# A change to a kernel

A Trainium2 kernel in raw Bass. Each change is traced through the code before it is run; then its result is given, and at the end why.

## The inputs

From the reference program:

~~~python
D_MODEL = 1024
BATCH = 1
SEQ = 1024
DEPTH = 1
D_MIX = D_MODEL
D_SGU = D_MIX // 2
SGU_GROUPS = 4
SGU_GROUP_DIM = D_SGU // SGU_GROUPS
CHUNK = 128
N_HEADS = 8
HEAD_DIM = (D_MIX - D_SGU) // N_HEADS
N_KV_HEADS = 2
GQA_GROUP = N_HEADS // N_KV_HEADS
ROT_DIM = HEAD_DIM // 4
ROPE_THETA = 500000.0
IDX_HEADS = 8
IDX_DIM = 64
TOPK_MAX = 256
Q_BLOCK = 128
D_FF = 4 * D_MODEL
EPS = 1e-6
COL_SIZES = (D_SGU, D_SGU,
             N_HEADS * HEAD_DIM,
             N_KV_HEADS * HEAD_DIM,
             N_KV_HEADS * HEAD_DIM,
             IDX_HEADS * IDX_DIM,
             IDX_DIM,
             IDX_HEADS)
D_IN = sum(COL_SIZES)
_first_inputs = first_inputs
_narrow_inputs = first_inputs
RWKV_WIDTH = D_MODEL // 2
RWKV_HEAD = 64
RWKV_HEADS = RWKV_WIDTH // RWKV_HEAD
DECAY_LORA = 64
AAA_LORA = 64
GATE_LORA = 128
LNX_EPS = 64e-5
DECAY_SCALE = math.exp(-0.5)
SSM_WIDTH = D_MODEL // 2
SSM_GROUP = 16
SSM_GROUPS = SSM_WIDTH // SSM_GROUP
SSM_STATE = 64
def setup_inputs(seed=0):
    out = dict(first_inputs(seed))
    for name, value in second_inputs(seed + 1).items():
        if name != "x":
            out[name + "_2"] = value
    return out
def setup_inputs(seed=0):
    import zlib
    import numpy as np
    out = dict(_drawn_inputs(seed))
    spreads = {}
    factors = {}
    for name, (base, spread) in spreads.items():
        noise = np.random.default_rng([zlib.crc32(name.encode()), seed]).standard_normal(out[name].shape)
        drawn = base * np.exp(spread * noise) if base else spread * noise
        out[name] = __import__('jax').numpy.asarray(drawn.astype(out[name].dtype))
    for name, factor in factors.items():
        out[name] = (out[name] * factor).astype(out[name].dtype)
    return out
~~~

## The kernel

This version passes the check below. Parts that the changes do not touch are left out, as marked.

~~~python
from contextlib import ExitStack, nullcontext
import numpy as np
import concourse.bass as bass
from concourse import mybir
P = 128
S = 1024
D = 1024
HALF = 512
KT = D // P
NT = S // P
D_SGU = 512
HEADS = 8
# ... lines 13 to 70 left out
class Core:
# ... lines 72 to 104 left out
    def sbuf(self, ctx, name, shape, dt=F32):
        n = self.names[name] = self.names.get(name, 0) + 1
# ... lines 107 to 114 left out
    def pair(self, ctx, name, shape):
        return [self.sbuf(ctx, name + part, shape, F32R)[:] for part in ("_high", "_low")]
# ... lines 117 to 145 left out
    def wait(self, n=None):
# ... lines 147 to 150 left out
def split(dve, chain, x, high, low):
# ... lines 152 to 154 left out
    return dve.tensor_tensor(out=low, in0=x, in1=high.bitcast(F32), op=ALU.subtract)
def round_tile(act, K, k, x, high):
    act.activation(high[:, k, :], x[:, k, :], ACT.Copy).then_inc(K.tile_high.sem, 1)
def rest_of_tile(dve, K, high0, k, x, high, low):
    dve.wait_ge(K.tile_high.sem, high0 + k + 1)
    dve.tensor_tensor(out=low[:, k, :], in0=x[:, k, :], in1=high[:, k, :].bitcast(F32), op=ALU.subtract) \
# ... lines 161 to 169 left out
def rms_norm(nc, K, ctx, src, tiles, out, gain, bias=None, add=None, size=None, eps="eps",
             side=None, store=None):
# ... lines 172 to 277 left out
def opening(nc, K, x, of, cos, sin, room, w_val):
# ... lines 279 to 281 left out
    with ExitStack() as ctx:
# ... lines 283 to 285 left out
        part, row, sq = room[:, 0, :], room[0:1, 1, :], room[:, 2:4, :]
# ... lines 287 to 297 left out
        _, after = K.turn_of_ring()
# ... lines 299 to 308 left out
        with nc.Block(no_gpsimd_drain=True) as block:
            @block.sync
            def _(sp):
# ... lines 312 to 314 left out
                for half in range(2):
                    tiles = slice(4 * half, 4 * half + 4)
# ... lines 317 to 327 left out
            def _(pe):
# ... lines 329 to 352 left out
                for t in range(KT):
                    mm = pe.matmul(psum[:, 6, t:t + 1], part[:, t * P:(t + 1) * P], K.const("ones")[:, 0:1],
# ... lines 355 to 368 left out
            def _(dve):
                c = Chain(dve, K.dve_done)
                def add_slab(i):
                    s = by_dve[i]
                    k, to = s % KT, part if s < KT else second
# ... lines 374 to 397 left out
                reduce_angle(dve, c, sin[:], turns, angle, 0.0)
# ... lines 399 to 419 left out
            def _(act):
# ... lines 421 to 439 left out
                act.activation(cos[:], sin[:], ACT.Abs).then_inc(K.act_done.sem, 1)
                act.wait_ge(K.act_done.sem, act0 + 2)
                act.activation(cos[:], cos[:], ACT.Sin, scale=-1.0, bias=quarter[:]).then_inc(K.act_done.sem, 1)
                act.activation(sin[:], sin[:], ACT.Sin).then_inc(K.act_done.sem, 1)
# ... lines 444 to 454 left out
PARTNER = [i + 8 if i % 16 < 8 else i - 8 for i in range(32)]
SCORED = [7, 6, 5, 4, 3, 2]
# ... lines 457 to 464 left out
GROUPS = ((0, 1, 2), (3, 4), (5, 6, 7))
LAST_ROTATED = (8, 9)
TURN = 16
# ... lines 468 to 473 left out
def rotate_and_score(nc, K, x, parts, rot, cos, sin, packed, partner, score, val, w_idx, w_val, bits):
# ... lines 475 to 479 left out
    ahead, after = K.turn_of_ring()
    assert ahead
    steps = [(b, h) for b in SCORED for h in range(HEADS)]
    wide = HEADS * len([b for b in SCORED if b >= 4])
    pairs_by_tile = [sum(n for (t, _), n in PAIRS_BEFORE.items() if t == tile) for tile in range(N)]
    assert 2 * sum(pairs_by_tile) == len(steps)
    with ExitStack() as ctx:
# ... lines 487 to 489 left out
        group_of = {t: g for g, tiles in enumerate(GROUPS) for t in tiles}
# ... lines 491 to 495 left out
        (rows_packed, swapped, times_sin, times_cos, rotated, scores_ready, relu_done, score_added, causal_done) = (
            K.flag(n).sem for n in ("rot_rows_packed", "rot_swapped", "rot_times_sin", "rot_times_cos", "rotated",
# ... lines 498 to 506 left out
        def first_bank(i):
            return 4 + 2 * (i % 2) if i < wide else 4 + i % 4
        def dots(i):
            n = (steps[i][0] + 1) * P
            return two(first_bank(i))[:, 0:n] if i < wide else psum[:, first_bank(i), 0:n]
        def relu(i):
            n = (steps[i][0] + 1) * P
            return rot[:, N - 2 + i % 2, 0:n] if i < wide else rot[:, N - 1, i % 2 * HALF:i % 2 * HALF + n]
        with nc.Block(no_gpsimd_drain=True) as block:
# ... lines 516 to 547 left out
            def _(pe):
                def score_pair(p):
                    if p in (0, 2):
                        wait_unpacked(pe, len(GROUPS[0]) if p == 0 else QI + 4)
                    if p:
                        pe.wait_ge(relu_done, 2 * p if 2 * p <= wide else 2 * p - 2)
                    for i in (2 * p, 2 * p + 1):
                        b, h = steps[i]
                        rows, n = slice((h % 2) * HD, (h % 2 + 1) * HD), (b + 1) * P
# ... lines 557 to 571 left out
                for t in range(N):
# ... lines 573 to 575 left out
                    for k in range(KT):
                        for _ in range(PAIRS_BEFORE.get((t, k), 0)):
                            score_pair(p)
                            p += 1
                        if t == 0:
                            pe.wait_ge(K.tile_split.sem, tile0 + k + 1)
                        at = slice(k * P, (k + 1) * P)
                        for m, (w, v) in enumerate(((w_high, high), (w_high, low), (w_low, high))):
                            for h in range(2):
                                mm = pe.matmul(psum[:, 2 * (t % 2) + h, :], w[:, t % 2, at],
                                               v[:, k, h * HALF:(h + 1) * HALF], start=(k == 0 and m == 0),
                                               stop=(k == KT - 1 and m == 2))
                    mm.then_inc(K.slab_used.sem, 1)
                pe.wait_ge(relu_done, len(steps))
                K.stay_busy(pe, 4, 5)
            @block.scalar
            def _(act):
                def round_w(t):
                    act.wait_ge(K.slab_loaded[t % RING].sem, loaded0[t % RING] + 16 * (t // RING + 1))
                    act.activation(w_high[:, t % 2, :], K.ring[:, t % RING, :], ACT.Copy).then_inc(K.slab_high.sem, 1)
                def make_relu(i):
                    act.wait_ge(scores_ready, i + 1)
                    if i == 0:
                        act.wait_ge(mod_added.sem, mod_added.n + FIRST_BY_RING)
                    elif i == wide:
                        act.wait_ge(score_added, i)
                    elif i >= 2:
                        act.wait_ge(score_added, i - 1)
                    act.activation(relu(i), dots(i), ACT.Relu, scale=HD ** -0.5).then_inc(relu_done, 1)
                round_w(0)
                for k in range(KT):
                    round_tile(act, K, k, x, high)
                round_w(1)
                i = 0
                for t in range(N):
                    for _ in range(2 * pairs_by_tile[t]):
                        make_relu(i)
                        i += 1
                    wait_used(act, t)
                    if t >= N - 2:
                        act.wait_ge(score_added, 2 * sum(pairs_by_tile[:t + 1]))
                    act.activation(rot[:, t, :], two(2 * (t % 2)), ACT.Copy).then_inc(K.acc_free.sem, 1)
                    if t + 2 < N:
                        round_w(t + 2)
            @block.gpsimd
            def _(pool):
                def pack(t):
                    at = 2 * TURN * GROUPS[group_of[t]].index(t)
                    pool.wait_ge(K.acc_free.sem, kept0 + t + 1)
                    if at == 0 and t:
                        wait_unpacked(pool, t)
                    for h in range(2):
                        pool.dma_start(packed[at + h * TURN:at + (h + 1) * TURN, :], rot[h * HD:h * HD + TURN, t, :]) \
                            .then_inc(rows_packed, 16)
                def unpack(g):
                    pool.wait_ge(rotated, g + 1)
                    for n, t in enumerate(GROUPS[g]):
                        for h in range(2):
                            at = 2 * TURN * n + h * TURN
                            pool.dma_start(rot[h * HD:h * HD + TURN, t, :], packed[at:at + TURN, :]).then_inc(unpacked.sem, 16)
                def mask_own(b, fill, wait_for):
                    if wait_for:
                        pool.wait_ge(score_added, wait_for)
                    own = score[:, score_at(b) + b * P:score_at(b + 1)]
                    pool.affine_select(out=own, in_=own, pattern=[[-1, P]], compare_op=ALU.is_ge, fill=fill,
                                       base=0, channel_multiplier=1).then_inc(causal_done, 1)
                for bit in range(31):
                    pool.memset(bits[:, 0, bit:bit + 1], (2 << bit) - 1)
                    pool.memset(bits[:, 1, bit:bit + 1], 1 << bit)
                for g, tiles in enumerate(GROUPS):
                    for t in tiles:
                        pack(t)
                    unpack(g)
                pool.memset(score[:, 0:score_at(2)], 0.0).then_inc(causal_done, 1)
                pool.wait_ge(causal_done, 1)
                for b in (0, 1):
                    mask_own(b, AWAY, 0)
                for a, b in enumerate(SCORED):
                    mask_own(b, FAR, HEADS * (a + 1))
                pool.wait_ge(causal_done, 3 + len(SCORED))
            @block.vector
            def _(dve):
                def split_w(t):
# ... lines 659 to 675 stand in the diff
                    dve.tensor_scalar(w_idx[:, n, :], psum[:, 4 + n % 4, P:P + HEADS], HEADS ** -0.5, None,
                                      op0=ALU.mult).then_inc(values_copied.sem, 1)
                def add_mod(q):
                    n, k = divmod(q, KT)
                    if q < FIRST_BY_RING:
                        slab = slots[q % 4]
                        dve.wait_ge(landed[q % 4].sem, landed0[q % 4] + 16 * (q // 4 + 1))
                    else:
                        m = q - FIRST_BY_RING
                        slab = K.ring[:, 2 + m % 2, :]
                        dve.wait_ge(K.slab_loaded[2 + m % 2].sem, loaded0[2 + m % 2] + 16 * (2 + m // 2 + 1))
                    to, weight = x[:, n, :], K.silu_c[:, k:k + 1]
                    if k == 0:
                        ins = dve.tensor_scalar(to, slab, weight, None, op0=ALU.mult)
                    else:
                        dve.wait_ge(mod_added.sem, mod_added.n + q)
                        ins = dve.scalar_tensor_tensor(out=to, in0=slab, scalar=weight, in1=to, op0=ALU.mult,
                                                       op1=ALU.add)
                    ins.then_inc(mod_added.sem, 1)
                def add_head(i):
                    b, h = steps[i]
                    n = (b + 1) * P
                    to, w = score[:, score_at(b):score_at(b) + n], w_idx[:, b, h:h + 1]
                    dve.wait_ge(relu_done, i + 1)
                    if h == 0:
                        if i == 0:
                            dve.wait_ge(mod_added.sem, mod_added.n + FIRST_BY_RING)
                        ins = dve.tensor_scalar(to, relu(i), w, None, op0=ALU.mult)
                    else:
                        dve.wait_ge(score_added, i)
                        ins = dve.scalar_tensor_tensor(out=to, in0=relu(i), scalar=w, in1=to, op0=ALU.mult, op1=ALU.add)
                    ins.then_inc(score_added, 1)
                split_w(0)
                for k in range(KT):
                    rest_of_tile(dve, K, xhigh0, k, x, high, low)
                    copy_values(k)
                split_w(1)
                dve.wait_ge(K.tile_split.sem, tile0 + KT)
                i = j = 0
                for t in range(N):
                    many = 2 * pairs_by_tile[t]
                    if 1 <= t and t + 1 < N:
                        split_w(t + 1)
                    adds = MOD_ADDED_IN[t] if t < len(MOD_ADDED_IN) else 0
                    for n in range(4):
                        for _ in range(adds // 4 + (n < adds % 4)):
                            add_mod(j)
                            j += 1
# ... lines 724 to 731 stand in the diff
    K.acc_free.n += N
    K.tile_high.n += KT
    for f, many in ((mod_added, LATER), (unpacked, 32 * (N - len(LAST_ROTATED))), (values_made, NT),
                    (values_copied, NT)) + tuple((f, 16 * FIRST_BY_RING // 4) for f in landed):
        f.n += many
    K.tile_split.n += KT
    for t in range(N):
        K.slab_loaded[t % RING].n += 16
    for q in range(FIRST_BY_RING, LATER):
        K.slab_loaded[2 + q % 2].n += 16
GATED_SQUARES, GATED_SUM = (0, 1, 4), 0
def select_and_gate(nc, K, parts, merged, score, bits, rot, found, cos, sin, packed):
    high, low = parts
    zu = merged[:, 0:4, :]
    TILES = len(SCORED)
    NARROW, FOLDS = TILES - 1, 3
    UNFOLDED = (0, 10, 11, 12, 13, 14, 15, 20, 21, 22, 26, 29)
    folded = [i for i in range(31) if i not in UNFOLDED]
    LEFT = (SCORED[NARROW] + 1) * P >> (FOLDS - 1)
    ours, theirs = slice(SIGNED, TILES), slice(0, SIGNED)
    slabs = 2 * RING
    ahead, after = K.turn_of_ring()
    assert ahead
    with ExitStack() as ctx:
        def ints(name, shape):
            return K.sbuf(ctx, name, shape, I32)
        K.sbuf(ctx, "room_of_h_high", [P, 4, S])
        zv = K.sbuf(ctx, "gate_tokens", [P, NT, D_SGU])
        K.sbuf(ctx, "room_of_h_low", [P, 4, S])
        w_high = K.sbuf(ctx, "weight_high", [P, 2, KT * P], F32R)
        w_low = K.sbuf(ctx, "weight_low", [P, 2, KT * P], F32R)
        power = K.sbuf(ctx, "minus_half", [P, 1])
        above = K.sbuf(ctx, "above", [P, 2, S], mybir.dt.uint8)
        signs = K.sbuf(ctx, "signs", [P, SIGNED, S], mybir.dt.bfloat16)
        count = K.sbuf(ctx, "count", [P, TILES])
        below = K.sbuf(ctx, "below_zero", [P, TILES])
        most, side, grow = (K.sbuf(ctx, n, [P, SIGNED]) for n in ("most_less", "side", "to_next"))
        take, sign, test, top = (ints(n, [P, TILES]) for n in ("bit_taken", "sign_bits", "test_bits", "top_bit"))
        step = ints("step_bits", [P, 31, TILES])
        w = K.sbuf(ctx, "w_spatial", [P, 4, P])
        bias = K.sbuf(ctx, "b_spatial", [P, 4, P])
        ms = K.sbuf(ctx, "mean_squares", [P, NT, 4])
        marks = K.sbuf(ctx, "marks", [P, (SCORED[NARROW] + 1) * P])[:]
        partner = K.sbuf(ctx, "rot_partners", [P, S])
        mixed = [rot[:, 2 + m // 2, m % 2 * HALF:(m % 2 + 1) * HALF] for m in range(4)] * 2
        mixed[6:8] = [merged[:, 4, m * HALF:(m + 1) * HALF] for m in range(2)]
        gated_squares = [rot[:, o, :] for o in GATED_SQUARES]
        gated_squared = K.sq_ready
        scrap = mixed[0]
        used0, loaded0, load0 = K.slab_used.n, [f.n for f in K.slab_loaded], K.load_done.n
        pool0, pe0 = K.pool_done.n, K.pe_done.n
        mod_made = K.shared_flag("mod_added")
        (slab_rounded, slab_split, token_ready, token_gelued, gate_gelued, squared, mean_made, power_set, inverted, normed, mask_made,
         mix_ready, mix_biased, test_made, signs_counted, narrow_folded, rows_packed, rotated) = (K.flag(n).sem for n in (
             "gate_slab_rounded", "gate_slab_split", "token_ready", "token_gelued", "gate_gelued", "gate_squared", "gate_mean",
             "minus_half_set", "gate_inverted", "gate_normed", "gate_mask_made", "mix_ready", "mix_biased", "test_made",
             "signs_counted", "narrow_folded", "last_rot_rows_packed", "last_rows_rotated"))
        unpacked, turned_rows = K.shared_flag("rot_last_unpacked"), slice(0, 2 * TURN * len(LAST_ROTATED))
        def half_of(t, part):
            return part[:, t // 2, (t % 2) * HALF:(t % 2 + 1) * HALF]
        with nc.Block(no_gpsimd_drain=True) as block:
            @block.sync
            def _(sp):
                sp.dma_start(w[:], K.dram["w_spatial"]).then_inc(K.load_done.sem, 16)
                sp.dma_start(bias[:], K.dram["b_spatial"].broadcast_to([P, 4, P])).then_inc(K.load_done.sem, 16)
                sp.wait_ge(K.shared_flag("rot_unpacked").sem, K.shared_flag("rot_unpacked").n)
                for n, t in enumerate(LAST_ROTATED):
                    for h in range(2):
                        at, of = (2 * n + h) * TURN, h * HD
                        sp.dma_start(packed[at:at + TURN, :], rot[of:of + TURN, t, :]).then_inc(rows_packed, 16)
                        for u in range(2):
                            sp.dma_start(partner[at + 8 * u:at + 8 * u + 8, :], rot[of + 8 - 8 * u:of + 16 - 8 * u, t, :]) \
                                .then_inc(rows_packed, 16)
                for s in range(RING, slabs):
                    sp.wait_ge(K.slab_used.sem, used0 + s + 1)
                    sp.dma_start(K.ring[:, s % RING, :], K.dram["w_u"][s - RING]) \
                        .then_inc(K.slab_loaded[s % RING].sem, 16)
                prefetch(sp, K, after, used0, slabs)
                sp.wait_ge(rotated, 3)
                for n, t in enumerate(LAST_ROTATED):
                    for h in range(2):
                        at = (2 * n + h) * TURN
                        sp.dma_start(rot[h * HD:h * HD + TURN, t, :], packed[at:at + TURN, :]).then_inc(unpacked.sem, 16)
            @block.tensor
            def _(pe):
                def tokens(n, k, first, last):
                    slot, cols, at = k // 2, slice(k % 2 * D_SGU, (k % 2 + 1) * D_SGU), slice(n * P, (n + 1) * P)
# ... lines 819 to 840 left out
                def gate(t):
# ... lines 842 to 848 left out
                    for k in range(4):
                        at = slice(k * P, (k + 1) * P)
# ... lines 851 to 897 left out
            def _(act):
# ... lines 899 to 939 left out
                for i in range(31):
                    count_signs(i)
                    for n in GELUS.get(i, ()):
# ... lines 943 to 953 left out
            def _(pool):
# ... lines 955 to 964 left out
                def rest_of_slab(slot):
                    pool.wait_ge(slab_rounded, slot + 1)
                    pool.tensor_tensor(out=w_low[:, slot, :], in0=K.ring[:, slot, :], in1=w_high[:, slot, :].bitcast(F32),
                                       op=ALU.subtract).then_inc(slab_split, 1)
                def rest_of_half(t):
                    pool.wait_ge(slab_rounded, 2 + t + 1)
                    pool.tensor_tensor(out=half_of(t, w_low), in0=K.ring[:, t, 0:HALF], in1=half_of(t, w_high).bitcast(F32),
                                       op=ALU.subtract).then_inc(slab_split, 1)
# ... lines 973 to 988 left out
                def rotate_last(part):
                    rows, other = packed[turned_rows, :], partner[turned_rows, :]
                    if part == 0:
                        pool.wait_ge(rows_packed, 6 * 16 * len(LAST_ROTATED))
                        ins = pool.tensor_tensor(out=rows, in0=rows, in1=cos[turned_rows, :], op=ALU.mult)
                    elif part == 1:
                        ins = pool.tensor_tensor(out=other, in0=other, in1=sin[turned_rows, :], op=ALU.mult)
                    else:
                        pool.wait_ge(rotated, 2)
                        ins = pool.tensor_tensor(out=rows, in0=rows, in1=other, op=ALU.subtract)
                    ins.then_inc(rotated, 1)
# ... lines 1000 to 1009 left out
                for i in range(31):
# ... lines 1011 to 1022 left out
                    for n in SCALED.get(i, ()):
                        scale(n)
                    for t in REST.get(i, ()):
                        rest_of_half(t)
                    for m in GATED.get(i, ()):
# ... lines 1028 to 1032 left out
            def _(dve):
# ... lines 1034 to 1100 left out
                wide = [P, 31, TILES]
                c(dve.tensor_tensor(out=step[:], in0=bits[:, 0, :].unsqueeze(2).broadcast_to(wide),
                                    in1=sign[:].unsqueeze(1).broadcast_to(wide), op=ALU.bitwise_and))
                c(dve.tensor_tensor(out=step[:], in0=step[:], in1=bits[:, 1, :].unsqueeze(2).broadcast_to(wide),
# ... lines 1105 to 1108 left out
                for i in range(31):
# ... lines 1110 to 1113 left out
                    for m in BIASED.get(i, ()):
# ... lines 1115 to 1151 left out
def attend(nc, K, rot, val, never, found, out, gated):
# ... lines 1153 to 1170 left out
    with ExitStack() as ctx:
# ... lines 1172 to 1220 left out
        for i in range(len(steps)):
            masked_first.append(max([bank_user.get(bank, -1) + 1 for bank in logit_banks(i)]))
# ... lines 1223 to 1228 left out
        with nc.Block(no_gpsimd_drain=True) as block:
# ... lines 1230 to 1254 left out
            def _(pe):
                def logits(p):
# ... lines 1257 to 1259 left out
                    for lo in range(0, n, HALF):
                        w = min(HALF, n - lo)
                        for i in pair:
# ... lines 1263 to 1265 left out
                            rows = slice((u % 2) * HD, (u % 2 + 1) * HD)
# ... lines 1267 to 1282 left out
                def values(a, part):
                    b = order[a]
                    if part == 0:
# ... lines 1286 to 1290 left out
                    for k in range(part * (b + 1) // 4, (part + 1) * (b + 1) // 4):
# ... lines 1292 to 1295 left out
                    if part == 3:
# ... lines 1297 to 1318 left out
                for p in range(pairs + 5):
# ... lines 1320 to 1329 left out
                    if p == pairs + 1:
                        for part in range(4):
                            values(NT - 1, part)
# ... lines 1333 to 1386 left out
            def _(dve):
# ... lines 1388 to 1390 left out
                def select(j, part):
                    s, n = never[:, score_at(SCORED[j]):score_at(SCORED[j] + 1)], (SCORED[j] + 1) * P
                    found_j, same, at = found[:, j:j + 1].bitcast(F32), equal[:, 0:n], rank[:, 0:n]
                    if part == 0:
                        c(dve.tensor_scalar(above[:, 0:n], s, found_j, None, op0=ALU.is_gt, op1=ALU.add,
                                            accum_out=count[:]))
                    if part == 1:
                        c(dve.tensor_scalar(same, s, found_j, AWAY, op0=ALU.not_equal, op1=ALU.mult))
                    if part == 2:
                        c(dve.tensor_scalar(need[:], count[:], -AWAY, AWAY * TOPK, op0=ALU.mult, op1=ALU.add))
                        c(dve.tensor_tensor_scan(at, away[:].broadcast_to([P, n]), same, 0.0, ALU.add, ALU.subtract))
                    if part == 3:
                        c(dve.scalar_tensor_tensor(out=same, in0=at, scalar=need[:], in1=same, op0=ALU.subtract,
                                                   op1=ALU.min))
                    if part == 4:
# ... lines 1406 to 1468 left out
def mix_and_ffn(nc, K, x_twin, room_twin, hid_twin, weights, x_from, w_up, w_down, gain, bias, first, x_dram, kept, out=None, shared_block=None):
# ... lines 1470 to 1472 left out
    ahead, after = K.turn_of_ring()
    assert ahead
    halves = (slice(0, HALF), slice(HALF, S))
# ... lines 1476 to 1481 left out
    def tiles(buf, i, n=1):
# ... lines 1483 to 1513 left out
    for n, (what, _) in enumerate(steps):
        w_landed.append((w_landed[n - 3] if n >= 3 else 0) + 16 * W_LOADS[what])
        tiles_by.append((tiles_by[-1] if n else 0) + (2 if what == "p65" else 1) * OUTS)
        w_adds_by.append((w_adds_by[-1] if n else 0) + {"p65": 2, "p7": 1, "p3": 1}.get(what, 0))
    made = [0]
    with ExitStack() as ctx:
# ... lines 1520 to 1536 left out
        def term(buf, plain_buf, i):
            low = slice((8 * i + 4) * HALF, (8 * i + 8) * HALF)
# ... lines 1539 to 1580 left out
        h11_relu, relu_done = relus_done, Share(relus_done, PAIRS)
# ... lines 1582 to 1643 left out
        def next_w(n):
            at = slice(n * KT * P, (n + 1) * KT * P)
            return pair_high[:, 0:4 * HALF][:, at], pair_high[:, 4 * HALF:8 * HALF][:, at]
        ahead_of_next = [next_w(n) for n in range(2)] if first else None
        with nc.Block(no_gpsimd_drain=True) if shared_block is None else nullcontext(shared_block) as block:
            @block.sync
            def _(sp):
# ... lines 1651 to 1687 left out
                def load_w(n):
# ... lines 1689 to 1704 left out
                    elif what == "p65":
                        at = slice((u % 2) * HALF, (u % 2 + 1) * HALF)
# ... lines 1707 to 1810 left out
            def _(pe):
                def sum_of(bank, of, begins=True, ends=True):
                    return pe.matmul(psum[:, bank, :], ones, of, start=begins, stop=ends)
                def mix(half, t, inside=None):
# ... lines 1815 to 1818 left out
                    for k in range(KT):
                        if t == 0:
                            wait(pe, pair_split, half * KT + k + 1)
                        at = slice(k * P, (k + 1) * P)
# ... lines 1823 to 2334 left out
            def _(dve):
                def rest(high, low, of):
                    return dve.tensor_tensor(out=low, in0=of, in1=plain(high), op=ALU.subtract)
# ... lines 2338 to 2405 left out
                def rest_of_first_h(k):
# ... lines 2407 to 2409 left out
                    if bias is None:
                        ins = dve.tensor_tensor(out=low, in0=of, in1=high, op=ALU.subtract)
                    else:
                        ins = dve.scalar_tensor_tensor(out=low, in0=of, scalar=bias(k), in1=high, op0=ALU.add, op1=ALU.subtract)
# ... lines 2414 to 2416 left out
                def wide(at):
                    return at.rearrange("p (t f) -> p t f", f=HALF)
                def make_term(of, a, b, sign=None):
                    if sign is None:
                        ins = dve.tensor_tensor(out=wide(of[2]), in0=a, in1=b, op=ALU.subtract)
                    else:
                        ins = dve.scalar_tensor_tensor(out=wide(of[2]), in0=a, scalar=-1.0, in1=b, op0=ALU.mult, op1=ALU.subtract)
# ... lines 2424 to 2454 left out
                def hidden_terms(i):
# ... lines 2456 to 2460 left out
                    dve.tensor_tensor(out=slots[:, 0:2, :], in0=slots[:, 3:5, :],
                                      in1=h12[i % 2].rearrange("p (s f) -> p s f", s=1).to_broadcast([P, 2, HALF]),
                                      op=ALU.subtract).then_inc(t_hid.sem, 1)
                    wait(dve, t_hid, 3 * i + 1)
                    dve.scalar_tensor_tensor(out=tiles(of, 2), in0=tiles(of, 1), scalar=-1.0, in1=tiles(of, 3), op0=ALU.mult,
                                             op1=ALU.subtract).then_inc(t_hid.sem, 1)
                    wait(dve, t_hid, 3 * i + 2)
                    wait(dve, h21_made, i + 1)
                    dve.scalar_tensor_tensor(out=tiles(of, 5), in0=tiles(of, 2), scalar=-1.0, in1=tiles(of, 6), op0=ALU.mult,
                                             op1=ALU.subtract).then_inc(t_hid.sem, 1)
# ... lines 2471 to 2504 left out
                def add_second(h, t, count):
                    add_scaled(h, t, output_of(h, t), 40, count, tmp_down, root_o_down, ALU.add if t < OUTS else ALU.subtract)
# ... lines 2507 to 2554 left out
                for m in range(PAIRS + 1):
# ... lines 2556 to 2572 left out
                    if m == 10:
# ... lines 2574 to 2580 left out
                        make_term(t2, wide(t1[2]), quarter(1, 1), -1.0)
                    if m == 11:
                        wait(dve, t_made, 2)
                        make_term(t4, wide(t2[2]), quarter(0, 1), -1.0)
                        wait(dve, t_rounded, 1)
                        dve.tensor_tensor(out=wide(b22[1]), in0=quarter(1, 1), in1=plain(wide(b22[0])), op=ALU.subtract) \
# ... lines 2587 to 2617 left out
                for n in range(STEPS):
# ... lines 2619 to 2627 left out
                    if n == 40:
                        for t in range(OUTS):
# ... lines 2630 to 2632 left out
                            else:
                                add_output(residual(1, OUTS + t), residual(1, OUTS + t), OUTS + t, ALU.subtract)
# ... lines 2635 to 2651 left out
                    if not first and 42 <= n < 46:
                        wait(dve, c_added, OUTS + n - 42 + 1)
                        add_early(1, OUTS + n - 42, tiles(y21, n - 42), 2 * OUTS + n - 42 + 1, ALU.subtract)
# ... lines 2655 to 2706 left out
                else:
                    for t in range(OUTS):
                        wait(dve, tile_ended, tiles_by[STEPS - 2] + t + 1)
                        add_output(residual(0, OUTS + t), residual(0, OUTS + t), t, ALU.subtract)
# ... lines 2711 to 2751 left out
def shift_and_features(nc, K, h, parts, parts_dram, decay_dram, gate_dram, mag, s5_dram, w_ahead, block):
# ... lines 2753 to 2762 left out
    ahead, after = K.turn_of_ring()
# ... lines 2764 to 2779 left out
    ACT_EVENTS += ["dt", "sin", "cos", "half", "exp_small"]
# ... lines 2781 to 2783 left out
    with ExitStack() as ctx:
# ... lines 2785 to 2795 left out
        M, B = SSM_TILES, BLOCK
        dt, are, small, em, theta, turns, cos, sin, half, t0, t1, nr, ar, ai, rden, cr, ci = (
# ... lines 2798 to 2819 left out
        def lag_rows(g, s):
            at = ((g + s) % 2) * HD
            return slice(at, at + 16)
        def lag_columns(s):
            at = s // 2 % 4 * P
            return slice(at, at + P)
# ... lines 2826 to 2829 left out
        def wide(x, n):
# ... lines 2831 to 2836 left out
        def of_heads(odd):
            return slice(odd * HD, (odd + 1) * HD)
# ... lines 2839 to 2845 left out
        def at(g):
            return slice(g * HALF, (g + 1) * HALF)
# ... lines 2848 to 2861 left out
        with nullcontext():
            @block.vector
            def _(dve):
# ... lines 2865 to 2879 left out
                def rates_and_run(j, g):
# ... lines 2881 to 2892 left out
                    done(("before", j, g), dve.tensor_tensor(out=tmp[:, g, :], in0=run[:, g, :], in1=rate[:, g, :],
                                                             op=ALU.subtract))
# ... lines 2895 to 2931 left out
                def small_angles():
# ... lines 2933 to 2936 left out
                    reduce_angle(dve, c, sin[:], turns[:], theta[:], 0.0)
# ... lines 2938 to 2948 left out
                def coefficients():
# ... lines 2950 to 2959 left out
                    c(dve.tensor_tensor(out=ai[:], in0=mag[:], in1=sin[:], op=ALU.mult))
# ... lines 2961 to 2966 left out
                    for o, x, y, op in ((cr, are[:], a_im, ALU.add), (ci, a_im, are[:], ALU.subtract)):
# ... lines 2968 to 2971 left out
                def decay_powers():
# ... lines 2973 to 2978 left out
                    for n in (2, 4, 8):
# ... lines 2980 to 2982 left out
                        c(dve.tensor_tensor(out=pw[:, 0, :, n], in0=t0[:], in1=t1[:], op=ALU.subtract))
                        c(dve.scalar_tensor_tensor(out=pw[:, 1, :, n], in0=pr, scalar=2.0, in1=pi, op0=ALU.mult,
                                                   op1=ALU.mult))
                        if n < 8:
                            more = n - 1
                            nr_, ni_ = wide(pw[:, 0, :, n], more), wide(pw[:, 1, :, n], more)
                            er, ei = pw[:, 0, :, 1:n], pw[:, 1, :, 1:n]
                            for o, x, y, op in ((0, er, ei, ALU.subtract), (1, ei, er, ALU.add)):
# ... lines 2991 to 2994 left out
                def inputs_scaled():
                    dve.wait_ge(K.load_done.sem, s5_load0 + 16 * LOADS)
                    for o, x, y, op in ((b1, b_re, b_im, ALU.subtract), (b2, b_im, b_re, ALU.add)):
                        c(dve.tensor_tensor(out=o, in0=x, in1=wide(cr[:], 16), op=ALU.mult))
                        c(dve.tensor_tensor(out=t16, in0=y, in1=wide(ci[:], 16), op=ALU.mult))
# ... lines 3000 to 3004 left out
                def inputs_to_state(o):
# ... lines 3006 to 3009 left out
                    x, y, op = ((b1, b2, ALU.subtract), (b2, b1, ALU.add))[o]
# ... lines 3011 to 3014 left out
                def state_to_outputs(o):
                    if o == 0:
                        c(dve.tensor_scalar(c_im[:], c_im[:], -1.0, None, op0=ALU.mult))
                    x, y, op = ((c_re, c_im, ALU.add), (c_im, c_re, ALU.subtract))[o]
# ... lines 3019 to 3030 left out
                def phase_powers():
                    c(dve.tensor_copy(power[:, 0, 0, :], cos[:]))
                    c(dve.tensor_copy(power[:, 1, 0, :], sin[:]))
                    for m in range(1, 10):
# ... lines 3035 to 3037 left out
                        c(dve.tensor_tensor(out=power[:, 0, m, :], in0=t0[:], in1=t1[:], op=ALU.subtract))
# ... lines 3039 to 3044 left out
                def more_phases(m, parts_of=(0, 1)):
                    n = 1 << m
                    pc, ps = wide(power[:, 0, m + 3, :], n), wide(power[:, 1, m + 3, :], n)
                    er, ei = table[:, 0, :, 0:n], table[:, 1, :, 0:n]
                    part = product.rearrange("p s m c -> p (s m c)")[:, 0:M * n].rearrange("p (s n) -> p s n", n=n)
                    for o in parts_of:
                        x, y, op = ((er, ei, ALU.subtract), (ei, er, ALU.add))[o]
                        c(dve.tensor_tensor(out=table[:, o, :, n:2 * n], in0=x, in1=pc, op=ALU.mult))
                        c(dve.tensor_tensor(out=part, in0=y, in1=ps, op=ALU.mult))
                        c(dve.tensor_tensor(out=table[:, o, :, n:2 * n], in0=table[:, o, :, n:2 * n],
                                            in1=part, op=op))
# ... lines 3056 to 3112 left out
            def _(sp):
# ... lines 3114 to 3150 left out
                def load_state_space():
                    sp.wait_ge(act_sem, act_at["a", WT - 1, 1])
                    for to, name in ((b_re, "b_re"), (b_im, "b_im"), (c_re, "c_re"), (c_im, "c_im")):
                        for g in range(2):
                            rows = slice(g * HD, (g + 1) * HD)
# ... lines 3156 to 3215 left out
            def _(pe):
                c = Chain(pe, K.pe_done)
                def product(n, inside=None):
# ... lines 3219 to 3223 left out
                    for k in range(KT):
                        if k == KT // 2 and inside:
                            inside()
                        cols = slice(k * P, (k + 1) * P)
# ... lines 3228 to 3232 left out
                def part_of_half(n, g, k):
                    cols = slice(k * P, (k + 1) * P)
# ... lines 3235 to 3254 left out
                def rates(j, g):
                    cols = slice(j * P, (j + 1) * P)
# ... lines 3257 to 3321 left out
            def _(act):
# ... lines 3323 to 3361 left out
                    act.wait_ge(dve_sem, dve_at["before", j, g])
# ... lines 3363 to 3378 left out
                def angles():
                    act.wait_ge(dve_sem, made["angles"])
                    for name, x in (("sin", sin), ("cos", cos), ("half", half)):
# ... lines 3382 to 3392 left out
                for n in range(N):
# ... lines 3394 to 3400 left out
                    if n in (22, 23):
                        copy_stage(n - 22, (win_turned, n - 21), (slice(0, P),))
# ... lines 3403 to 3439 left out
def proj_slot(n, part):
    return 2 - 2 * (n % 2) + part
def rwkv_chunks(nc, K, parts_dram, con, decay, y, bonus, gate, room, more_room, u_tokens, u_dram, block, w_parts):
    H, LEVELS = HEADS, 4
    TURNS = 4
    with ExitStack() as ctx:
# ... lines 3446 to 3490 left out
        ROWS = (slice(0, HD), slice(HD, P))
# ... lines 3492 to 3504 left out
        def tokens(n):
            return slice(n * P, (n + 1) * P)
        def chunk(c):
            return slice(c * CH, (c + 1) * CH)
# ... lines 3509 to 3515 left out
        with nullcontext():
# ... lines 3517 to 3533 left out
            def _(pe):
# ... lines 3535 to 3540 left out
                def scores(n, jj):
# ... lines 3542 to 3557 left out
                    for jp in range(2):
                        j = 2 * jj + jp
                        for c in range(2):
                            for odd in range(2):
                                cols = slice(jp * 256 + c * P, jp * 256 + (c + 1) * P)
# ... lines 3563 to 3598 left out
                def turn_ends(n):
                    pe.wait_ge(low_masked, n + 1)
                    for c in range(2):
                        for j in range(WT):
                            mm = pe.transpose(psum[:, 6 + c, j * P:(j + 1) * P], pair(n, slice(0, P), BETA_END, j, c),
# ... lines 3604 to 3642 left out
                def wide(rows, bank):
                    return lambda k, odd, j: psum[rows(k, odd), 2 * (j // 2) + bank(k, odd), j % 2 * P:(j % 2 + 1) * P]
                def solve_first(n):
                    pe.wait_ge(tt_made, (LEVELS + 1) * (n + 1))
                    pe.wait_ge(bv_copied, n + 1)
                    products = by_quadrant(wide(lambda k, odd: ROWS[k], lambda k, odd: odd),
# ... lines 3649 to 3654 left out
                def solve_across(n):
                    pe.wait_ge(off_made, n + 1)
                    pe.wait_ge(x0_copied, 2 * n + 1)
                    products = by_quadrant(wide(lambda k, odd: ROWS[odd], lambda k, odd: k),
# ... lines 3659 to 3663 left out
                def solve_last(n):
                    pe.wait_ge(x1_made, 2 * n + 1)
                    products = by_quadrant(wide(lambda k, odd: ROWS[k], lambda k, odd: odd),
# ... lines 3667 to 3890 left out
            def _(dve):
# ... lines 3892 to 3928 left out
                def make_x1(n):
                    for q in range(2):
                        at = slice(2 * q, 2 * q + 2)
# ... lines 3932 to 4087 left out
def u2_tokens(nc, K, parts, room, con, decay, decay_dram, block):
    high, low = parts
    used0, loaded0 = K.slab_used.n, [f.n for f in K.slab_loaded]
    ahead, after = K.turn_of_ring()
    assert ahead and WT == RING
    with ExitStack() as ctx:
# ... lines 4094 to 4103 left out
        with nullcontext():
            @block.sync
            def _(sp):
# ... lines 4107 to 4110 left out
                for half, rows in enumerate((slice(0, HD), slice(HD, P))):
# ... lines 4112 to 4120 left out
            def _(dve):
# ... lines 4122 to 4126 left out
                for i, k in enumerate(reversed(range(KT))):
                    at = slice(k * P, (k + 1) * P)
# ... lines 4129 to 4131 left out
                    dve.tensor_tensor(out=w_low[:, :, at], in0=x, in1=w_high[:, :, at].bitcast(F32),
                                      op=ALU.subtract).then_inc(K.slab_split.sem, 1)
# ... lines 4134 to 4137 left out
            def _(pe):
                for i, k in enumerate(reversed(range(KT))):
                    pe.wait_ge(K.slab_split.sem, split0 + i + 1)
                    at = slice(k * P, (k + 1) * P)
                    for m in range(BLOCK):
# ... lines 4143 to 4145 left out
                        for part, (x, w) in enumerate(((high, w_high), (high, w_low), (low, w_high))):
                            mm = pe.matmul(K.psum[:, m, :], x[:, k, j:S:BLOCK], w[:, :, at],
                                           start=(i == 0 and part == 0), stop=(i == KT - 1 and part == 2))
# ... lines 4149 to 4169 left out
def ssm_steps(nc, K, s5, u, places):
# ... lines 4171 to 4202 left out
    def state_inputs(pe, four):
# ... lines 4204 to 4206 left out
        for o in range(2):
            for i in range(4):
                for g in range(2):
                    rows = slice(g * HD, (g + 1) * HD)
# ... lines 4211 to 4216 left out
    def turn_inputs(c, four):
        dve = c.eng
        tiles = slice(4 * four, 4 * four + 4)
# ... lines 4220 to 4229 left out
        for o, op in ((0, ALU.add), (1, ALU.subtract)):
# ... lines 4231 to 4240 left out
    def turn_states(c, four):
        dve = c.eng
        tiles = slice(4 * four, 4 * four + 4)
# ... lines 4244 to 4251 left out
        for o, (out, op) in enumerate(((x_re, ALU.subtract), (x_im, ALU.add))):
# ... lines 4253 to 4258 left out
def rwkv_output(nc, K, out, y, parts, w_parts, g_a, gate_dram, s5, s5_dram, u_dram, last_tile, ssm, block):
# ... lines 4260 to 4267 left out
    ahead, after = K.turn_of_ring()
# ... lines 4269 to 4273 left out
    with nullcontext():
# ... lines 4275 to 4295 left out
        with nullcontext():
# ... lines 4297 to 4389 left out
            def _(dve):
# ... lines 4391 to 4395 left out
                def rest_of_y(g, k):
                    wait_rounded(dve, g, k)
                    dve.tensor_tensor(out=low(g, k), in0=source(g, k), in1=high(g, k).bitcast(F32), op=ALU.subtract) \
# ... lines 4399 to 4440 left out
def ssm_blocks(nc, K, s5, ssm, y, block):
# ... lines 4442 to 4444 left out
    with ExitStack() as ctx:
# ... lines 4446 to 4453 left out
        with nullcontext():
# ... lines 4455 to 4464 left out
            def _(pe):
# ... lines 4466 to 4475 left out
                def add_states(four):
                    if four == 0:
                        pe.wait_ge(q_landed.sem, q_landed.n + 16)
                    for o in range(2):
                        pe.wait_ge(K.dve_done.sem, at["states", four, o])
                        for g in range(2):
                            rows = slice(g * HD, (g + 1) * HD)
# ... lines 4483 to 4539 left out
def combine(nc, K, ya, yb, ys, gate, gate_dram, last_four, block):
# ... lines 4541 to 4549 left out
    ahead, after = K.turn_of_ring()
# ... lines 4551 to 4555 left out
    with ExitStack() as ctx:
# ... lines 4557 to 4565 left out
        with nullcontext():
# ... lines 4567 to 4646 left out
            def _(dve):
# ... lines 4648 to 4669 left out
                for n in range(LAST):
# ... lines 4671 to 4674 left out
                    else:
                        dve.wait_ge(K.acc_free.sem, accfree0 + n + 1)
                        mix(n // 2, slice(0, S), n // 2 + 1).then_inc(K.posted.sem, 1)
                dve.wait_ge(half_passed, 1)
                mix(KT - 1, slice(0, HALF), KT)
                dve.wait_ge(K.acc_free.sem, accfree0 + N)
                mix(KT - 1, slice(HALF, S), KT + 1).then_inc(K.posted.sem, 1)
# ... lines 4682 to 4686 left out
def build(nc, dram):
    with ExitStack() as ctx:
# ... lines 4689 to 4699 left out
        with ExitStack() as proj:
# ... lines 4701 to 4706 left out
            with ExitStack() as angles:
                cos, sin, packed = (K.sbuf(angles, name, [P, S]) for name in ("cos", "sin", "rot_rows"))
                with ExitStack() as inner:
                    parts = K.pair(inner, "h", [P, KT, S])
                    w_val = score[:, 0:KT * 136].rearrange("p (k f) -> p k f", k=KT)
                    opening(nc, K, merged, x_t, cos, sin, rot, w_val)
                    rotate_and_score(nc, K, merged, parts, rot, cos, sin, packed, score[:, 0:S], score, val, w_idx, w_val, bits)
                select_and_gate(nc, K, parts, merged, score, bits, rot, found, cos, sin, packed)
# ... lines 4715 to 4742 left out
        with ExitStack() as sm:
            y = K.sbuf(sm, "y", [P, WT, S])
            with ExitStack() as rw:
                M = SSM_TILES
# ... lines 4747 to 4894 left out
~~~

## The check

Each version is built for the chip and then run in the instruction-level simulator with its race detector on. The run must end, and the outputs must be finite and agree with the reference within bounds. A version can fail by a data race, a semaphore race, a deadlock, NaN or inf, wrong values, a read of memory that it has not written, or a refusal by the build. The simulator fills memory that was never written with NaN and refuses most reads of bytes that still belong to an earlier tile.

## Change 1, to the kernel above

~~~diff
--- before.py
+++ after.py
@@ -659,17 +659,30 @@
                     dve.wait_ge(K.slab_high.sem, high0 + t + 1)
                     dve.tensor_tensor(out=w_low[:, t % 2, :], in0=K.ring[:, t % RING, :],
                                       in1=w_high[:, t % 2, :].bitcast(F32), op=ALU.subtract).then_inc(K.slab_split.sem, 1)
-                def rotate(g):
-                    tiles = GROUPS[g]
-                    rows, other = slice(0, 2 * TURN * len(tiles)), partner
-                    dve.wait_ge(rows_packed, 32 * (tiles[-1] + 1))
-                    dve.stream_shuffle(other[rows], packed[rows, :], PARTNER).then_inc(swapped, 1)
+                def group_rows(g):
+                    return slice(0, 2 * TURN * len(GROUPS[g]))
+                def swap_partners(g):
+                    rows = group_rows(g)
+                    dve.wait_ge(rows_packed, 32 * (GROUPS[g][-1] + 1))
+                    dve.stream_shuffle(partner[rows], packed[rows, :], PARTNER).then_inc(swapped, 1)
+                def times_cosine(g):
+                    rows = group_rows(g)
                     dve.wait_ge(swapped, g + 1)
                     dve.tensor_tensor(out=packed[rows, :], in0=packed[rows, :], in1=cos[rows, :], op=ALU.mult).then_inc(times_cos, 1)
-                    dve.tensor_tensor(out=other[rows], in0=other[rows], in1=sin[rows, :], op=ALU.mult).then_inc(times_sin, 1)
+                def times_sine(g):
+                    rows = group_rows(g)
+                    dve.wait_ge(swapped, g + 1)
+                    dve.tensor_tensor(out=partner[rows], in0=partner[rows], in1=sin[rows, :], op=ALU.mult).then_inc(times_sin, 1)
+                def join_rotated(g):
+                    rows = group_rows(g)
                     dve.wait_ge(times_cos, g + 1)
                     dve.wait_ge(times_sin, g + 1)
-                    dve.tensor_tensor(out=packed[rows, :], in0=packed[rows, :], in1=other[rows], op=ALU.subtract).then_inc(rotated, 1)
+                    dve.tensor_tensor(out=packed[rows, :], in0=packed[rows, :], in1=partner[rows], op=ALU.subtract).then_inc(rotated, 1)
+                def rotate(g):
+                    for part in (swap_partners, times_cosine, times_sine, join_rotated):
+                        part(g)
+                LAST_GROUP = len(GROUPS) - 1
+                between_heads = {(8, 1): (swap_partners,), (8, 2): (times_cosine, times_sine), (8, 3): (join_rotated,)}
                 def copy_values(n):
                     dve.wait_ge(values_made.sem, values_made.n + n + 1)
                     dve.tensor_copy(val[:, n, :], psum[:, 4 + n % 4, 0:P])
@@ -724,8 +737,10 @@
                         for _ in range(many // 4 + (n < many % 4)):
                             add_head(i)
                             i += 1
-                        if n == 1 and t - 1 in (2, 4, 7):
+                        if n == 1 and t - 1 in (2, 4):
                             rotate(group_of[t - 1])
+                        for part in between_heads.get((t, n), ()):
+                            part(LAST_GROUP)
     K.slab_used.n += N
     K.slab_high.n += N
     K.slab_split.n += N
~~~

### Trace

1. Hunk one touches `rotate(g)` in the Vector block.
 - It is divided into `swap_partners`, `times_cosine`, `times_sine` and `join_rotated`. A new `rotate(g)` calls them in that order.
 - Buffers are `packed`, `partner`, `cos`, `sin`. Semaphores are `rows_packed`, `swapped`, `times_cos`, `times_sin`, `rotated`.
 - `LAST_GROUP` and `between_heads`, with keys (8,1), (8,2), (8,3), are new.

 Hunk two touches the placement. Tile 7 leaves the `t - 1 in (2, 4)` test, and the parts of the last group run after the heads of rounds n = 1, 2, 3 of t = 8.

2. Does each part run once per group? `GROUPS` has three entries, so `LAST_GROUP` is 2. `unpacked` grows by `32 * (N - len(LAST_ROTATED))`. Tiles 0 to 7 are unpacked and 8, 9 are last, so N is 10 and t = 8 occurs. At t = 3, n = 1, group 0 runs. At t = 5, n = 1, group 1 runs, since `group_of[4]` is 1. At t = 8 the old code ran `rotate(2)`; the new one runs the swap at n = 1, two products at n = 2 and the join at n = 3. `swapped`, `times_cos`, `times_sin` and `rotated` still end at 3.

3. Operands: `group_rows(2)` is rows 0:96, as three tiles take 2*16*3 rows. The old `other` was `partner`, so `partner[rows]` and `packed[rows, :]` are the same views as before. All are SBUF operands starting at partition 0, so the Trainium skill's quadrant hang condition on two SBUF inputs (VectorE: Two Vector instructions with no wait between them) does not arise. The closures are defined before the loop that calls them.

4. Data order inside group 2. The swap waits `rows_packed >= 32 * (7 + 1)` = 256, exactly eight tiles of two 16-counting copies. The cosine product overwrites `packed` only after `swapped >= 3`, so the swap has finished reading. The sine product waits `swapped >= 3` too. The join waits `times_cos >= 3` and `times_sin >= 3`. The skill warns that a same-engine read after a write needs a semaphore even with DRAIN (VectorE: The DRAIN you can't avoid); each of these reads has one. For groups 0 and 1 the only new instruction is a repeated `swapped` wait that is already met.

5. Can Pool touch the rows in the widened interval? After `pack(7)` it enters `unpack(2)` and stops at `rotated >= 3`, which the join alone provides. Its later `memset(score[:, 0:score_at(2)], 0.0)` also lies behind that wait. Thus neither `packed` nor the start of `score` is changed by Pool before the join completes.

6. Could the delay make a cycle? Vector needs `relu_done >= i + 1` for the heads of rounds 2 and 3. Scalar needs `scores_ready`, and PE needs `wait_unpacked` only at p = 0 (three tiles) and p = 2 (`QI + 4`).
 - The value of `QI` is left out. Pairs 0 and 1 need only three tiles, which fits the index key in tile 0 and its queries in tiles 1 to 4. That makes the second threshold 5.
 - Groups 0 and 1 supply five tiles by t = 5, so no score of t = 8 depends on group 2.

 Scalar's tile 8 wait on `score_added` is met by heads that precede the join in Vector order. The swap needs `pack(7)`, hence `acc_free` of tile 7, which Scalar posts before its t = 8 relus. No cycle appears in the printed lines; the left-out sync lines 516 to 547 cannot be checked for one.

7. What writes `partner` between swap and join? The build call passes `score[:, 0:S]` as `partner`, so it is columns 0:1024 of `score`. Taking block b as (b + 1) * 128 columns, in ascending order as the mask slices suggest, the offsets are `score_at(2)` = 384, `score_at(3)` = 768 and `score_at(4)` = 1280. Heads of blocks 7 to 4 write from column 1280 upwards and are disjoint. A head of block 3 writes 768:1280, overlapping `partner` at 768:1024; block 2 writes 384:768, wholly inside it. Thus the new placement is safe only while every head of rounds 2 and 3 of t = 8 has i < 32.

8. Which heads are those? `wide` is 8 * 4 = 32. Through round 1 of t = 8 at most 32 heads may have been added in the passing kernel, since its swap there would spoil block 3. A lower bound also exists: `relu(i)` for i < 32 uses `rot[:, N - 2 + i % 2, ...]`. At the end of t = 8 Scalar writes `rot[:, 8, :]`, which must survive, so every wide head is made by then. At least 32 heads are done at the end of t = 8.
 - If the count is exactly 32, the last head in round 3 is i = 31 (block 4, columns 1280 and up), and the 16 narrow heads fall in t = 9, which has eight k positions for eight pairs.
 - If it is 34 or more, head 32 (block 3, h = 0) would write columns 768:1280 before the join. The join would subtract score data from the rotated rows, and the sine product could also spoil block 3, giving wrong values.

 `PAIRS_BEFORE` lies in the left-out lines 468 to 473, so the exact count is not printed.

9. Remaining places. `add_mod` writes `x[:, n, :]`, not `partner`. Its early slabs, wherever they lie, are finished before head 0 by the `FIRST_BY_RING` wait, and the later ones are in `K.ring`. The tables `cos` and `sin` are not written here. PE's reads of tiles 5 to 7 are not among the score pairs; the next phase waits on `rot_unpacked`, whose total is unchanged. PSUM use is untouched.

10. Weighing: waits, counts and operands of the divided rotation are complete. The riskiest access is the last group's `partner` held across the heads of rounds 2 and 3. Pool is closed off by `pool.wait_ge(rotated, g + 1)`. Block 3 is kept away only if the wide heads end with tile 8, which the `rot` scratch lines make likely but do not prove. A pass is forecast, with wrong values as the chief alternative.

Verdict before the run: it passes the check (chance of passing: 62 in 100).

### Result

The version failed with a data race.

~~~text
RaceCondition: Single-core race (core 0)
WRITE(score) without proper synchronization with prior op READ(score) which is DVE instruction #151, but this WRITE is only synchronized with DVE instructions through #150.
Prior Instruction I-1716 : DVE TensorTensor wait:S[rot_times_sin]>=3 out=[dt.float32@rot_rows_set:[[1024, 96], [1, 1024]]] in=[dt.float32@rot_rows_set:[[1024, 96], [1, 1024]], dt.float32@score_set:[[4608, 96], [1, 1024]]] op=AluOpType.subtract  update:S[rotated]++1
Current Instruction I-1718 : DVE TensorScalarPtr wait:S[relu_done]>=33 out=[dt.float32@score_set+768:[[4608, 128], [1, 512]]] in=[dt.float32@q_k_qi_ki_set+9216:[[10240, 128], [1, 512]], dt.float32@w_idx_set+24:[[64, 128], [1, 1]]] op0=AluOpType.mult reverse0=False op1=AluOpType.bypass reverse1=False apply_transpose=False is_tensor_scalar_addr=False is_scalar_tensor_tensor=False is_tensor_tensor_scan=False negate_second_output=False  update:S[score_added]++1
~~~

## Trying a fix

The prior instruction is the join of group 2: it waits `rot_times_sin` >= 3 and reads `partner`, columns 0:1024 of `score`. The current one is head 32: `relu_done` >= 33, output `score_set+768` with 512 columns, block 3 at h = 0. The join does come first, but `add_head` waits for `score_added` only when h is not 0. The relu of head 32 waits `score_added` >= 32, which proves head 31, issued before the join, hence "only through #150". Nothing proves the join's read of 768:1024 finished. The line with key (8, 3) puts the join directly before this head; previously wide heads with `score_added` waits followed it. The repair needs a wait on `rotated` before the first narrow head. Waiting there keeps the new placement and covers all later heads.

~~~diff
--- before.py
+++ after.py
@@ -714,4 +714,6 @@
                         if i == 0:
                             dve.wait_ge(mod_added.sem, mod_added.n + FIRST_BY_RING)
+                        elif i == wide:
+                            dve.wait_ge(rotated, len(GROUPS))
                         ins = dve.tensor_scalar(to, relu(i), w, None, op0=ALU.mult)
                     else:
~~~

`wide` is 32 and `steps[32]` is block 3 with h = 0, so the new branch runs once, just before the reported write. The third increment of `rotated` comes from the join, which the message shows ahead of head 32 in Vector order, so the wait cannot deadlock. No count changes. Later heads and block 2 follow the same wait. What remains is a second fault hidden in the later unpacking of tiles 5 to 7, whose users are partly left out. Chance of passing: 88 in 100.

The patched version passed the check.

The run confirms that the added wait on `rotated` removes the race and brings no deadlock or wrong values; the patched version was not run on a chip. It cures the fault with the join's own increment. It keeps the division and placement of the rotation, and gives up starting head 32 before the join has finished. That "wide heads with `score_added` waits followed it" before the change is likely, as it rests on left-out `PAIRS_BEFORE`. That #150 is head 31 is likely for the same reason; the message does not name that instruction.

## Why change 1 failed

The rule, from the check's report, is that queue order alone does not order a write after a read between two Vector instructions. Before the change, heads issued in rounds 2 and 3 of t = 8 likely stood between the join and head 32, and their increments vouched for it. Neither version was run on a chip, so harm there is not shown: what the Trainium skill's VectorE page measures as stale is a same-engine read after a write, and this is a write after a read.

The trace in hindsight. The error lies in how steps 8 and 10 used step 7. Step 7's overlap arithmetic was right, and its condition, "the new placement is safe only while every head of rounds 2 and 3 of t = 8 has i < 32", is necessary. Steps 8 and 10 weighed the placement as if it were also sufficient. Step 8 took program order on Vector as enough for head 32 to overwrite what the join reads, though step 4 had looked for a semaphore at each read after a write.

The branch treated as safe, exactly 32 heads by the end of t = 8, is the one that failed. The other branch fails too, and step 8's own lower bound excludes fewer than 32, so the missing `PAIRS_BEFORE` did not matter to the verdict.

Step 10's "waits, counts and operands of the divided rotation are complete" covered the waits inside the rotation, not those of the next writer of `partner`.

To carry over. When an instruction is moved later on its own queue, trace the semaphore chain of the next instruction that overwrites what it reads, and of the next that touches what it writes. An increment from an instruction that used to follow it may now precede it and no longer vouch for it.
